# A change to a kernel

A Trainium2 kernel in raw Bass. Each change is traced through the code before it is run; then its result is given, and at the end why.

## The inputs

From the reference program:

~~~python
D_MODEL = 1024
BATCH = 1
SEQ = 2048
DEPTH = 1
CHUNK = 64
POOL_WIDTH = D_MODEL // 2
N_POOL_GROUPS = 4
POOL_GROUP = POOL_WIDTH // N_POOL_GROUPS
POOL_WINDOWS = (2, 4, 8, 16)
CONV_WIDTH = D_MODEL // 2
CONV_K = 3
N_BRANCHES = 2
N_EXPERTS = 64
TOP_K = 8
EXPERT_HIDDEN = 256
SHARED_HIDDEN = 256
ROUTED_SCALE = 2.5
ROW_BLOCK = 128
EPS = 1e-6
IN_COLS = POOL_WIDTH + 3 * CONV_WIDTH + N_BRANCHES * D_MODEL
kernel_name = "hybrid_pool_shortconv_moe_block"
_drawn_inputs = setup_inputs
def setup_inputs(seed: int = 0) -> dict:
    key = jax.random.key(seed)
    ks = jax.random.split(key, 24)
    f32 = jnp.float32
    nrm = lambda k, shape, fan_in: jax.random.normal(k, shape, f32) * (fan_in ** -0.5)
    d = D_MODEL
    return {
        "x": jax.random.normal(ks[0], (BATCH, SEQ, d), f32),
        "g_mix": 1.0 + 0.05 * jax.random.normal(ks[1], (d,), f32),
        "w_in": nrm(ks[2], (d, IN_COLS), d),
        "b_gate": 0.05 * jax.random.normal(ks[3], (N_BRANCHES * d,), f32),
        "w_pool_group": nrm(ks[4], (N_POOL_GROUPS, POOL_GROUP, POOL_GROUP), POOL_GROUP),
        "pool_scale": 1.0 + 0.1 * jax.random.normal(ks[5], (POOL_WIDTH,), f32),
        "w_pool_out": nrm(ks[6], (POOL_WIDTH, d), POOL_WIDTH),
        "conv_w": nrm(ks[7], (CONV_K, CONV_WIDTH), CONV_K),
        "w_conv_out": nrm(ks[8], (CONV_WIDTH, d), CONV_WIDTH),
        "w_o": nrm(ks[9], (d, d), d),
        "g_ffn": 1.0 + 0.05 * jax.random.normal(ks[10], (d,), f32),
        "w_router": nrm(ks[11], (d, N_EXPERTS), d),
        "router_bias": 0.01 * jax.random.normal(ks[12], (N_EXPERTS,), f32),
        "e_gate": nrm(ks[13], (N_EXPERTS, d, EXPERT_HIDDEN), d),
        "e_up": nrm(ks[14], (N_EXPERTS, d, EXPERT_HIDDEN), d),
        "e_down": nrm(ks[15], (N_EXPERTS, EXPERT_HIDDEN, d), EXPERT_HIDDEN),
        "s_gate": nrm(ks[16], (d, SHARED_HIDDEN), d),
        "s_up": nrm(ks[17], (d, SHARED_HIDDEN), d),
        "s_down": nrm(ks[18], (SHARED_HIDDEN, d), SHARED_HIDDEN),
        "g_final": 1.0 + 0.05 * jax.random.normal(ks[19], (d,), f32),
    }
def setup_inputs(seed=0):
    import zlib
    import numpy as np
    out = dict(_drawn_inputs(seed))
    spreads = {}
    factors = {}
    for name, (base, spread) in spreads.items():
        noise = np.random.default_rng([zlib.crc32(name.encode()), seed]).standard_normal(out[name].shape)
        drawn = base * np.exp(spread * noise) if base else spread * noise
        out[name] = __import__('jax').numpy.asarray(drawn.astype(out[name].dtype))
    for name, factor in factors.items():
        out[name] = (out[name] * factor).astype(out[name].dtype)
    return out
~~~

## The kernel

This version passes the check below. Parts that the changes do not touch are left out, as marked.

~~~python
from contextlib import ExitStack
from typing import NamedTuple
import numpy as np
import concourse.bass as bass
from concourse import mybir
F32 = mybir.dt.float32
F32R = mybir.dt.float32r
BF16 = mybir.dt.bfloat16
I32 = mybir.dt.int32
U32 = mybir.dt.uint32
ALU = mybir.AluOpType
ACT = mybir.ActivationFunctionType
AX = mybir.AxisListType
P = 128
D = 1024
S = 2048
KD = D // P
T = 512
NCH = S // T
TT = T // P
NT = S // P
G = 4
WINDOWS = (2, 4, 8, 16)
HALO = 16
MT = D // P
UNITS = 48
MERGE0, BACK0 = 4 * G, 4 * G + 3 * MT
NE = 64
TOPK = 8
H = 256
# ... lines 31 to 36 stand in the diff
NBT = (NB + P - 1) // P
LINE = 16
Q = 4
DQ = D // Q
TILES = 4
ROWS = S
LISTS = NE + 2
SHARED_LIST = NE + 1
PIECES = 6
class Slots(NamedTuple):
    quarters: object
    token: object
    weight: object
def wait(eng, sem, value):
    if isinstance(value, int) and value <= 0:
        return
    eng.wait_ge(sem, value)
def carry(eng, marks):
    eng.sem_inc(marks[eng.engine.name], 1)
def ds1(i):
    return bass.ds(i, 1)
def inverse_root(nc, pool, dst, src, minus_half):
    nc.gpsimd.tensor_scalar(dst, src, EPS, None, ALU.add)
    pool.drain()
    return nc.gpsimd.tensor_tensor(dst, dst, minus_half[:, :], ALU.pow)
def build(nc, x, units, wgroup, pool_scale, conv_w, b_gate, g_mix, g_ffn, g_final, w_router,
          router_bias, experts, inv_count, ident, tri, iotas, out):
    acc = nc.dram_tensor("acc", [S + P, D], F32, kind="Internal").ap()
    h2_dram = nc.dram_tensor("h2_dram", [S + P, D], F32, kind="Internal").ap()
    acc_odd = nc.dram_tensor("acc_odd", [S + P, D], F32, kind="Internal").ap()
    lists = nc.dram_tensor("lists", [LISTS * ROWS, 2], I32, kind="Internal").ap()
    with ExitStack() as ctx:
        def sem(name):
            return ctx.enter_context(nc.semaphore(name))
        marks = {n: sem(f"mark_{n}") for n in ("Pool", "PE", "DVE", "SP", "Activation")}
        table = ctx.enter_context(nc.sbuf_tensor("table", [1, 2 * NB + 2], I32))
        slots = Slots(ctx.enter_context(nc.sbuf_tensor("slot_quarters", [P, NBT * P, Q], I32)),
                      ctx.enter_context(nc.sbuf_tensor("slot_token", [P, NBT * P], F32)),
                      ctx.enter_context(nc.sbuf_tensor("slot_weight", [P, NBT * P], F32)))
        expert_raw = ctx.enter_context(nc.sbuf_tensor("expert_raw", [P, PIECES, D], F32))
        piece_in = [sem(f"piece_in{p}") for p in range(PIECES)]
        route(nc, sem, marks, table, slots, expert_raw, piece_in, experts, acc, acc_odd, h2_dram, lists, x, units,
              wgroup, pool_scale, conv_w, b_gate, g_mix, g_ffn, w_router, router_bias, inv_count, ident, tri, iotas)
        mixture(nc, sem, marks, table, slots, expert_raw, piece_in, (acc, acc_odd), h2_dram, experts, ident,
                g_final, out)
def route(nc, sem, marks, table, slots, expert_raw, piece_in, experts, acc, acc_odd, h2_dram, lists, x, units,
# ... lines 83 to 88 left out
    with ExitStack() as ctx:
        def sb(name, shape, dt=F32):
            return ctx.enter_context(nc.sbuf_tensor(name, shape, dt))
# ... lines 92 to 97 left out
        gffn = sb("gffn", [P, D])
# ... lines 99 to 107 left out
        raw = sb("raw", [P, 2, D])
# ... lines 109 to 121 left out
        x2 = sb("x2", [P, TT, D])
        h2 = sb("h2", [P, D])
        h2t = sb("h2t", [P, KD, P])
        junk = sb("junk", [P, D], BF16)
        YCOL, YTAIL = TT + 1, TT + 2
        mean = sb("mean", [P, YTAIL + TT])
        rstd = sb("rstd", [P, YTAIL + TT])
        minus_half = sb("minus_half", [P, 1])
# ... lines 130 to 154 left out
        tokid = sb("tokid", [P, NT], I32)
        pay = sb("pay", [P, TOPK, 2], I32)
        dest = sb("dest", [P, TOPK], I32)
        tail_pay = wg[:, 3, 0:2 * TT * TOPK].bitcast(I32).rearrange("p (i k two) -> p i k two", i=TT, two=2)
        tail_dest = wg[:, 3, 2 * TT * TOPK:3 * TT * TOPK].bitcast(I32).rearrange("p (i k) -> p i k", i=TT)
        blank = hot[:, 0:4, :].bitcast(I32).rearrange("p k (b two) -> p (k b) two", two=2)
        shared_list = hot[:, 4, 0:2 * (S // P)].bitcast(I32).rearrange("p (b two) -> p b two", two=2)
        nblk_i = bg[0:NE, 0:1].bitcast(I32)
# ... lines 163 to 168 left out
        end_i = bg[0:NE, 3:4].bitcast(I32)
        odd = bg[0:NE, 4:5]
        spread = h2t[:, KD - Q:KD, :]
        row_i = sb("row_i", [P, NBT], I32)
        block_list = raw[:, 0, 0:NBT * 2 * P].bitcast(I32).rearrange("p (t w) -> p t w", t=NBT)
        block_tok = raw[:, 1, 0:NBT * P].rearrange("p (t w) -> p t w", t=NBT)
        part_i = sb("part_i", [P, 1], I32)
# ... lines 176 to 246 left out
        def first_turned(i, half):
            bank = (proj[half] if i % 2 == 0 else banks[half][:, :])
# ... lines 249 to 257 left out
        def _(sp):
# ... lines 259 to 274 left out
            for dst, src in ((wg, wgroup), (icnt, inv_count), (pscale[:, 0:G], pool_scale), (cw, conv_w),
# ... lines 276 to 278 left out
                sp.dma_start(dst[tuple(slice(None) for _ in src.shape)], src).then_inc(const_in, 16)
            sp.dma_start(ones[:, :], iotas[0, :, 0:P]).then_inc(const_in, 16)
            load_units(0, 2, UNITS)
            with sp.Fori(0, NCH - 1) as b:
# ... lines 283 to 289 left out
                carry(sp, marks)
                sp.wait_ge(y_normed, c * TT)
                carry(sp, marks)
# ... lines 293 to 296 left out
            carry(sp, marks)
            sp.wait_ge(x_in[1], 16 * (NCH * TT // 2 - 1))
            carry(sp, marks)
# ... lines 300 to 306 left out
        def _(pool):
            def x_load(n, s):
                pool.wait_ge(x_turned, n - 1)
                carry(pool, marks)
                pool.dma_start(xin[s][:, :], x_tiles[ds1(n % NT)].rearrange("a p d -> p (a d)")
                               ).then_inc(x_in[s], 16)
            def x_norm(n, col):
                pool.wait_ge(x_mean, n + 1)
                carry(pool, marks)
                inverse_root(nc, pool, rstd[:, col:col + 1], mean[:, col:col + 1], minus_half
                             ).then_inc(x_rstd, 1)
            def y_norm(n, col=YCOL):
                pool.wait_ge(y_mean, n + 1)
                carry(pool, marks)
                inverse_root(nc, pool, rstd[:, col:col + 1], mean[:, col:col + 1],
                             minus_half).then_inc(y_rstd, 1)
            def scatter(n, dest=dest, pay=pay):
                pool.wait_ge(dest_ready, n + 2)
                carry(pool, marks)
# ... lines 326 to 329 left out
            nc.gpsimd.memset(minus_half[:, :], -0.5)
# ... lines 331 to 341 left out
            nc.gpsimd.iota(tokid[:, :], pattern=[[P, NT]], base=0, channel_multiplier=1
                           ).then_inc(rows_made, 1)
            pool.wait_ge(rows_made, 1)
            carry(pool, marks)
# ... lines 346 to 367 left out
            carry(pool, marks)
# ... lines 369 to 382 left out
            def tail_norm(q):
                col = slice(YTAIL + q, YTAIL + q + 1)
                pool.wait_ge(y_eps, q + 1)
                nc.gpsimd.tensor_tensor(rstd[:, col], mean[:, col], minus_half[:, :], ALU.pow).then_inc(y_rstd, 1)
# ... lines 387 to 392 left out
            pool.wait_ge(list_out, 16 * TOPK * NT + 16)
            for s in range(2):
                pool.wait_ge(x_in[s], 16 * (NCH * TT // 2 - 1))
            carry(pool, marks)
            pool.wait_ge(rows_ready, 1)
            carry(pool, marks)
# ... lines 399 to 404 left out
        def _(pe):
            def three(out_, sh, sl, vh, vl, first, last):
                nc.tensor.matmul(out_, sl, vh, start=first, stop=False)
                nc.tensor.matmul(out_, sh, vl, start=False, stop=False)
                return nc.tensor.matmul(out_, sh, vh, start=False, stop=last)
            def unit(u, k, out_):
                pe.wait_ge(unit_ready, u + 1)
                s = k % 2
                for kd in range(KD):
                    last = three(out_, uh[s][:, kd, :], ul[s][:, kd, :], hh[:, kd, :], hl[:, kd, :],
                                 kd == 0, kd == KD - 1)
                last.then_inc(unit_done, 1)
            def group(c, g):
# ... lines 418 to 421 left out
                three(ps_a[:, :], wgh[:, g, :], wgl[:, g, :], ph[:, :], pl[:, :], True, True
# ... lines 423 to 452 left out
            def front(c, before=None):
                u = c * UNITS
                pe.wait_ge(x_split, (c + 1) * TT)
                carry(pe, marks)
# ... lines 457 to 467 left out
                if before is not None:
                    pe.wait_ge(x2_added, c * 8 + 4)
                    carry(pe, marks)
                with pe.Fori(0, MT // 2) as i:
                    for d in range(2):
# ... lines 473 to 489 left out
                        for dst, vh, vl, k0 in ((ps_a, ah, al, 0), (ps_b, bh, bl, G)):
                            for g in range(G):
                                last = three(dst[:, :], uh[s][:, k0 + g, :], ul[s][:, k0 + g, :],
# ... lines 493 to 496 left out
            def back(c):
                u = c * UNITS + BACK0
                with pe.Fori(0, 2) as h:
                    for v in range(4):
# ... lines 501 to 505 left out
                        for i in range(TT):
# ... lines 507 to 510 left out
                            for kk in range(2):
                                kd = 2 * v + kk
                                tok = slice(i * P, (i + 1) * P)
                                last = three(banks[i][:, :], mh[:, kd, tok], ml[:, kd, tok],
                                             vh[:, kk, :], vl[:, kk, :], kd == 0, kd == KD - 1)
# ... lines 516 to 523 left out
            def tail(c):
                n = c * TT
                sums = [proj[0], proj[1], ps_a[:, :], ps_b[:, :]]
                def half(g, parts=range(4)):
                    i, h = TAIL_HALVES[g]
                    for v in parts:
# ... lines 530 to 538 left out
                        for kk in range(2):
                            kd = 2 * v + kk
                            tok = slice(i * P, (i + 1) * P)
                            last = three(sums[g % 4], mh[:, kd, tok], ml[:, kd, tok],
                                         vh[:, kk, :], vl[:, kk, :], kd == 0, kd == KD - 1)
                    if v == 3:
                        last.then_inc(half_done, 1)
                for v in range(4):
                    for g in range(3):
                        half(g, (v,))
                half(3)
                half(4)
                turn_y(n)
                half(5)
                router(n)
                turn_y(n + 1)
                half(6, (0, 1))
                count(n)
                half(6, (2, 3))
                router(n + 1)
                turn_y(n + 2)
                half(7)
# ... lines 561 to 607 left out
            for g in range(Q):
# ... lines 609 to 612 left out
        def _(act):
# ... lines 614 to 626 left out
            def square(src, col, signal):
                act.drain()
                nc.scalar.activation(junk[:, :], src, ACT.Square, scale=float(D) ** -0.5,
                                     accum_out=mean[:, col]).then_inc(signal, 1)
# ... lines 631 to 633 left out
            def y_square(i, added, col=YCOL):
# ... lines 635 to 637 left out
                carry(act, marks)
                square(src, slice(col, col + 1), y_mean)
# ... lines 640 to 652 left out
            def a_high(c, g):
                act.wait_ge(mixed_done, c * G + g + 1)
                copy(ah[:, g, :], ps_a[:, :], scale=pscale[:, g:g + 1]).then_inc(a_hi, 1)
# ... lines 656 to 693 left out
            def back(c):
                base = c * UNITS + BACK0
                with act.Fori(0, 2) as h:
                    for v in range(4):
# ... lines 698 to 700 left out
                        if v % 2 == 0:
# ... lines 702 to 704 left out
                            carry(act, marks)
                            square(xin[1 - s][:, :], bass.ds(h * 2 + s + 1, 1), x_mean)
            act.wait_ge(halo_zero, 1)
            nc.scalar.activation(junk[:, 0:HALO], uhalo[:, 0, :], ACT.Square)
# ... lines 709 to 712 left out
            for i in range(TT):
                act.wait_ge(first_in[i] if i < 2 else res_in, 16)
                carry(act, marks)
                square(x2[:, i, :], slice(i, i + 1), x_mean)
            for i in range(TT):
                act.wait_ge(x_turned, i + 1)
                for half in range(2):
                    last = copy(hh[:, 4 * half:4 * half + 4, i * P:(i + 1) * P], first_turned(i, half))
# ... lines 721 to 728 left out
            carry(act, marks)
            square(xin[0][:, :], slice(TT, TT + 1), x_mean)
# ... lines 731 to 759 left out
            act.wait_ge(h2_out, 16 * NT + 16)
        @block.vector
        def _(dve):
# ... lines 763 to 769 left out
            def x_scale(n, src, s, col):
                dve.wait_ge(x_rstd, n + 1)
                V.scalar_tensor_tensor(out=xin[s][:, :], in0=src, scalar=rstd[:, col],
                                       in1=gmix[:, :], op0=ALU.mult, op1=ALU.mult
# ... lines 774 to 778 left out
            def y_scale(i, n, col=YCOL):
# ... lines 780 to 783 left out
                V.scalar_tensor_tensor(out=h2[:, :], in0=src, scalar=rstd[:, col:col + 1],
                                       in1=gffn[:, :], op0=ALU.mult, op1=ALU.mult
                                       ).then_inc(y_normed, 1)
            def pool_group(c, g):
# ... lines 788 to 790 left out
                while width < w:
                    lo = 2 * width - 1 + (HALO - w)
                    V.tensor_tensor(win[turn][:, lo:], src[:, lo:], src[:, lo - width:HALO + T - width],
                                    ALU.add)
                    dve.drain()
                    src, width, turn = win[turn], 2 * width, 1 - turn
                V.scalar_tensor_tensor(out=pooled[:, :], in0=src[:, HALO:], scalar=1.0 / w,
                                       in1=ubuf[:, HALO:], op0=ALU.mult, op1=ALU.subtract)
                if isinstance(c, int) and c == 0:
                    dve.drain()
                    V.tensor_tensor(src[:, HALO:2 * HALO], src[:, HALO:2 * HALO], icnt[:, g, :], ALU.mult)
# ... lines 802 to 810 left out
            def a_low(c, g):
                dve.wait_ge(a_hi, c * G + g + 1)
                V.scalar_tensor_tensor(out=al[:, g, :], in0=ps_a[:, :], scalar=pscale[:, g:g + 1],
                                       in1=ah[:, g, :], op0=ALU.mult, op1=ALU.subtract
                                       ).then_inc(a_split, 1)
            def conv_cv(c, q):
# ... lines 817 to 819 left out
                V.tensor_tensor(cv[:, 2:], csb[:, :], proj[0], ALU.mult).then_inc(cv_done, 1)
                dve.drain()
                V.tensor_copy(cvhalo[:, q, :], cv[:, T:T + 2])
                V.tensor_scalar(tap, cv[:, 0:T], cw[:, q, 0:1], None, ALU.mult)
                for j in (1, 2):
                    dve.drain()
                    V.scalar_tensor_tensor(out=tap, in0=cv[:, j:j + T], scalar=cw[:, q, j:j + 1],
                                           in1=tap, op0=ALU.mult, op1=ALU.add)
                dve.drain()
            def conv_b(c, q):
                dve.wait_ge(unit_done, c * UNITS + 4 * q + 4)
                V.tensor_tensor(bcv, proj[1], tap, ALU.mult)
# ... lines 832 to 836 left out
            def choose(n, pay=pay, shared=True):
                dve.wait_ge(scored, n + 2)
                V.tensor_tensor(biased[:, :], sc[:, :], rbias[:, :], ALU.add)
# ... lines 840 to 850 left out
                V.tensor_tensor(hotx, hot[:, :, :], sc[:, None, :].to_broadcast([P, TOPK, NE]), ALU.mult)
                V.tensor_reduce(mask[:, :], hot[:, :, :].rearrange("p k e -> p e k"), AX.X, ALU.add
                                ).then_inc(masked, 1)
                dve.drain()
                V.tensor_reduce(w8[:, :], hotx, AX.X, ALU.add)
                dve.drain()
                V.tensor_reduce(den[:, :], w8[:, :], AX.X, ALU.add)
# ... lines 858 to 860 left out
                if shared:
                    dve.wait_ge(list_out, n * (16 * TOPK) + 16)
                V.tensor_copy(pay[:, :, 0], tokid[:, (slice(n, n + 1) if isinstance(n, int) else ds1(n))]
                              .to_broadcast([P, TOPK]))
                V.tensor_scalar(pay[:, :, :].bitcast(F32)[:, :, 1], w8[:, :], den[:, 0:1], SCALE,
                                ALU.mult, ALU.mult)
                dve.drain()
            def place(n, dest=dest):
                dve.wait_ge(ranked, n + 2)
                V.tensor_tensor(rank[:, :], banks[3][:, 0:NE], taken[:, :], ALU.add)
                dve.drain()
                V.tensor_tensor(taken[:, :], taken[:, :], banks[3][:, NE:2 * NE], ALU.add)
                V.tensor_tensor(total[:, :], total[:, :], banks[3][0:NE, 2 * NE:2 * NE + 1], ALU.add)
                V.tensor_tensor(hotx, hot[:, :, :], rank[:, None, :].to_broadcast([P, TOPK, NE]), ALU.mult)
                dve.drain()
                V.tensor_reduce(r8[:, :], hotx, AX.X, ALU.add)
                dve.drain()
                V.scalar_tensor_tensor(out=dest[:, :], in0=idxf[:, :], scalar=float(ROWS),
                                       in1=r8[:, :], op0=ALU.mult, op1=ALU.add).then_inc(dest_ready, 1)
                dve.drain()
            def front(c, before=None):
# ... lines 882 to 893 left out
                with dve.Fori(0, MT // 2) as i:
                    if before is not None:
                        y_scale(i, i + before * TT)
                    for d in range(2):
# ... lines 898 to 910 left out
                        V.tensor_tensor(m1, siga[:, :], ps_a[:, :], ALU.mult)
                        V.tensor_tensor(m2, sigb[:, :], ps_b[:, :], ALU.mult).then_inc(branches_read, 1)
                        dve.drain()
                        V.tensor_tensor(m1, m1, m2, ALU.add)
# ... lines 915 to 923 left out
            def back(c):
                base = c * UNITS + BACK0
                with dve.Fori(0, 2) as h:
                    for v in range(4):
# ... lines 928 to 930 left out
                        if v == 3:
                            dve.wait_ge(res_in, (c + 1) * 16)
                            for i in range(TT):
# ... lines 934 to 937 left out
                                part = x2[:, i, bass.ds(h * (D // 2), D // 2)]
                                V.tensor_tensor(part, part, banks[i][:, :], ALU.add
# ... lines 940 to 954 left out
            def first_low(i):
                dve.wait_ge(x_hi, i + 1)
                tok = slice(i * P, (i + 1) * P)
                for half in range(2):
                    ks = slice(4 * half, 4 * half + 4)
                    last = V.tensor_tensor(hl[:, ks, tok], first_turned(i, half), hh[:, ks, tok],
                                           ALU.subtract)
                last.then_inc(x_split, 1)
            for i in range(TT):
                if i >= 2:
                    dve.wait_ge(x_turned, i - 1)
                x_scale(i, x2[:, i, :], i % 2, slice(i, i + 1))
# ... lines 967 to 974 left out
            x_scale(TT, xin[0][:, :], 0, slice(TT, TT + 1))
# ... lines 976 to 990 left out
            def add_half(g):
                i, h = TAIL_HALVES[g]
                dve.wait_ge(half_done, g + 1)
                part = x2[:, i, h * (D // 2):(h + 1) * (D // 2)]
                V.tensor_tensor(part, part, sums[g % 4], ALU.add).then_inc(x2_added, 1)
            def tail_scale(q):
                col = slice(YTAIL + q, YTAIL + q + 1)
                dve.wait_ge(y_mean, n + q + 1)
                V.tensor_scalar(mean[:, col], mean[:, col], EPS, None, ALU.add).then_inc(y_eps, 1)
# ... lines 1000 to 1006 left out
            add_half(0)
            low(6)
            add_half(1)
            low(7)
            add_half(2)
            add_half(3)
            tail_scale(0)
            add_half(4)
            add_half(5)
# ... lines 1016 to 1018 left out
            add_half(6)
            tail_scale(2)
            tail_choose(1)
            add_half(7)
# ... lines 1023 to 1030 left out
            V.tensor_scalar(total[:, :], total[:, :], float(P - 1), None, ALU.add)
# ... lines 1032 to 1035 left out
            V.tensor_tensor(over[:, 0:NE], tri[0:NE, 0:NE], ident[0:NE, 0:NE], ALU.add)
# ... lines 1037 to 1045 left out
            V.tensor_tensor(odd[:, :], odd[:, :], ident[0:NE, NE - 1:NE], ALU.mult)
            dve.drain()
            V.tensor_tensor(bend[:, :], banks[0][0:NE, 0:1], odd[:, :], ALU.add)
            V.tensor_tensor(nblk[:, :], nblk[:, :], odd[:, :], ALU.add)
# ... lines 1050 to 1053 left out
            V.scalar_tensor_tensor(out=row_f, in0=eid_col, scalar=float(ROWS // P), in1=block_no,
                                   op0=ALU.mult, op1=ALU.add)
            V.tensor_scalar(past, eid_col, NE - 0.5, float(ROWS // P), ALU.is_ge, ALU.mult)
# ... lines 1057 to 1059 left out
            V.tensor_tensor(row_f, row_f, past, ALU.add)
            dve.drain()
            V.tensor_scalar(row_i[:, :], row_f, float(LISTS * ROWS // P - 1), None, ALU.min
# ... lines 1063 to 1066 left out
            V.tensor_scalar(eid_f[:, :], eid_ps, 1.0, None, ALU.add)
# ... lines 1068 to 1071 left out
            V.tensor_tensor(first_f[:, :], first_f[:, :], over[0:1, :], ALU.mult)
# ... lines 1073 to 1075 left out
            V.tensor_tensor(table[:, NB:2 * NB], first_f[:, :], eid_f[:, :], ALU.mult)
            V.tensor_copy(quarter[:, :], part_i[:, :])
            for g in range(Q):
                V.tensor_copy(spread[:, g, :].rearrange("p (q t) -> p q t", q=Q),
                              ident[:, None, g * (P // Q):(g + 1) * (P // Q)].to_broadcast([P, Q, P // Q]))
# ... lines 1081 to 1086 left out
            dve.wait_ge(tok_turned, 1)
            V.tensor_copy(slots.token[:, 0:NB], proj[0][:, 0:NB]).then_inc(tok_ready, 1)
            V.tensor_copy(slots.weight[:, 0:NB], proj[1][:, 0:NB])
            dve.wait_ge(tok_spread, 1)
            for g in range(Q):
                V.tensor_scalar(slots.quarters[:, 0:NB, g], banks[g][:, 0:NB], float(Q), quarter[:, 0:1],
                                ALU.mult, ALU.add)
            dve.drain()
def mixture(nc, sem, marks, table, slots, raw, piece_in, accs, h2_dram, experts, ident_in, g_final, out):
    acc_tiles = [a.rearrange("(n p) d -> n p d", p=P) for a in accs]
    out_tiles = out.rearrange("(n p) d -> n p d", p=P)
    h2_quarters = h2_dram.rearrange("r (q d) -> (r q) d", q=Q)
    KP = KD // 2
    PQ = P // Q
    with ExitStack() as ctx:
        def sb(name, shape, dt=F32):
            return ctx.enter_context(nc.sbuf_tensor(name, shape, dt))
# ... lines 1104 to 1109 stand in the diff
        xl = [sb(f"xl{s}", [P, KD, P], F32R) for s in range(2)]
        sg = sb("sg", [P, H])
        hid = sb("hid", [P, H])
        hth = [sb(f"hth{s}", [P, 2, P], F32R) for s in range(2)]
        htl = [sb(f"htl{s}", [P, 2, P], F32R) for s in range(2)]
        y = [sb(f"y{s}", [P, D]) for s in range(2)]
        tile_acc = [y[0], y[1], raw[:, 0, :], raw[:, 1, :]]
# ... lines 1117 to 1125 stand in the diff
        ps_h = ctx.enter_context(nc.psum_tensor("ps_h", [P, 2, P], F32))
        ps_y = [ctx.enter_context(nc.psum_tensor(f"ps_y{s}", [P, D], F32)) for s in range(2)]
        ident_ready = sem("ident_ready")
        gfin_in = sem("gfin_in")
        piece_hi = sem("piece_hi")
        piece_ready = sem("piece_ready")
        idx_ready = sem("idx_ready")
        xs_in = [sem(f"xs_in{s}") for s in range(2)]
        xs_turned = sem("xs_turned")
        xs_hi = sem("xs_hi")
        xs_split = sem("xs_split")
        gu_done = sem("gu_done")
        gate_sig = sem("gate_sig")
        hid_ready = sem("hid_ready")
        hid_turned = sem("hid_turned")
        hid_hi = sem("hid_hi")
        hid_split = sem("hid_split")
        down_done = sem("down_done")
        y_ready = sem("y_ready")
        y_out = [sem(f"y_out{s}") for s in range(2)]
# ... lines 1146 to 1152 stand in the diff
        block = ctx.enter_context(nc.Block())
        def pairs(eng):
            return eng.value_load(table[0:1, 2 * NB + 1:2 * NB + 2], min_val=NE,
                                  max_val=NBMAX // 2)
        def expert_of(eng, j):
            at = slice(j, j + 1) if isinstance(j, int) else ds1(j)
            return eng.value_load(table[0:1, at], min_val=0, max_val=NE)
        def opened(eng, j):
            return eng.value_load(table[0:1, bass.ds(j + NB, 1)], min_val=0, max_val=NE)
        @block.sync
        def _(sp):
            def load_expert(e):
                for p in range(PIECES):
                    wait(sp, piece_ready, (e - 1) * PIECES + p + 1)
                    src = experts[e] if isinstance(e, int) else experts[ds1(e % (NE + 1))].rearrange(
                        "a p f d -> p (a f) d")
                    sp.dma_start(raw[:, p, :], src[:, p, :]).then_inc(piece_in[p], 16)
            sp.dma_start(ident[:, :], ident_in).then_inc(ident_ready, 16)
            load_expert(1)
            sp.dma_start(gfin[:, :], g_final).then_inc(gfin_in, 16)
# ... lines 1173 to 1175 left out
                for d in (1, 2):
                    e = opened(sp, i * 2 + d)
                    with sp.If(e > 0):
                        load_expert(e + 1)
            for p in range(PIECES):
                sp.wait_ge(piece_in[p], 16 * (NE + 2))
            for s in range(2):
                sp.wait_ge(y_out[s], n * 16 + 16)
            carry(sp, marks)
            def load_tile(t):
                k = t % TILES
                if t >= TILES:
                    sp.wait_ge(tile_out[k], t // TILES * 16)
                sp.dma_start(tile_acc[k][:, :], acc_tiles[0][t]).then_inc(tile_in[k], 16)
                sp.dma_start(tile_odd[k], acc_tiles[1][t]).then_inc(tile_in[k], 16)
            for t in range(TILES):
# ... lines 1192 to 1197 stand in the diff
                for g in range(Q):
                    nc.gpsimd.indirect_dma_start(
                        xs[s][:, g * DQ:(g + 1) * DQ], None, h2_quarters,
                        bass.IndirectOffsetOnAxis(ap=gidx[s][:, g:g + 1], axis=0), **bound
                        ).then_inc(xs_in[s], 16)
            def gather_routed(s):
                gather(s, bounds_check=S * Q - 1, oob_is_err=False)
            def scatter(s):
                nc.gpsimd.indirect_dma_start(
                    accs[s], bass.IndirectOffsetOnAxis(ap=sidx[s][:, 0:1], axis=0), y[s][:, :], None,
                    bounds_check=S - 1, oob_is_err=False, compute_op=ALU.add).then_inc(y_out[s], 16)
            nc.gpsimd.memset(minus_half[:, :], -0.5)
            for j in range(6):
                if j == 2:
                    for s in range(2):
                        pool.dma_start(y[s][:, 0:P], h2_dram[S:S + P, 0:P]).then_inc(y_out[s], 16)
                pool.wait_ge(idx_ready, j + 1)
                if j >= 2:
                    pool.wait_ge(xs_turned, j - 1)
                    gather_routed(j % 2)
                else:
                    gather(j % 2)
            n = pairs(pool)
            with pool.Fori(0, n) as i:
                for d in (1, 2):
                    s = d % 2
                    pool.wait_ge(y_ready, i * 2 + (d + 2))
                    pool.wait_ge(y_out[1 - s], i * 16 + 16)
                    carry(pool, marks)
                    scatter(1 - s)
                    pool.wait_ge(idx_ready, i * 2 + (d + 6))
# ... lines 1229 to 1247 stand in the diff
                nc.tensor.matmul(out_, sl, vh, start=first, stop=False)
                nc.tensor.matmul(out_, sh, vl, start=False, stop=False)
                return nc.tensor.matmul(out_, sh, vh, start=False, stop=last)
            def piece(slot, p):
                if isinstance(slot, int):
                    return wh[:, slot * PIECES + p, :], wl[:, slot * PIECES + p, :]
                return tuple(w[:, ds1(slot * PIECES + p), :].rearrange("q a f -> q (a f)")
                             for w in (wh, wl))
            def gate_up(j, s, e):
                pe.wait_ge(xs_split, j + 1)
                wait(pe, hid_ready, j - 1)
                slot = e % 2
                for p in range(KP):
                    if p in (0, KP - 1) or isinstance(j, int) and j == 0:
                        ready = p + 1 if isinstance(j, int) and j == 0 or p else KP - 1
                        pe.wait_ge(piece_ready, e * PIECES + ready)
                    ph_, pl_ = piece(slot, p)
                    for b in range(2):
                        kd = 2 * p + b
                        last = three(ps_gu[s][:, :], xh[s][:, kd, :], xl[s][:, kd, :],
                                     ph_[:, b * 512:(b + 1) * 512], pl_[:, b * 512:(b + 1) * 512],
                                     kd == 0, kd == KD - 1)
                last.then_inc(gu_done, 1)
            def down(j, s, e, shared=None):
                pe.wait_ge(hid_split, j + 1)
                if shared is None or shared < 2:
                    pe.wait_ge(y_ready, j + 1)
                else:
# ... lines 1276 to 1281 stand in the diff
                        last = three(ps_y[s][:, b * 512:(b + 1) * 512], hth[s][:, kk, :],
                                     htl[s][:, kk, :], ph_[:, b * 512:(b + 1) * 512],
                                     pl_[:, b * 512:(b + 1) * 512], kk == 0, kk == 1)
                last.then_inc(down_done, 1)
            def turn_hidden(j):
                pe.wait_ge(hid_ready, j + 1)
                wait(pe, hid_split, j)
                for kk in range(2):
                    last = nc.tensor.transpose(ps_h[:, kk, :], hid[:, kk * P:(kk + 1) * P], ident[:, :])
                last.then_inc(hid_turned, 1)
            pe.wait_ge(ident_ready, 16)
            pe.sem_inc(down_done, 1)
            n = pairs(pe)
            gate_up(0, 0, 0)
            turn_hidden(0)
            gate_up(1, 1, expert_of(pe, 1))
            with pe.Fori(0, n) as i:
# ... lines 1299 to 1306 left out
            for t in range(NT):
                down(n * 2 + t, t % 2, NE, t)
                if t + 1 < NT:
                    turn_hidden(n * 2 + (t + 1))
                if t + 2 < NT:
                    gate_up(n * 2 + (t + 2), t % 2, NE)
        @block.scalar
        def _(act):
            def copy(dst, src, **kw):
                return nc.scalar.activation(dst, src, ACT.Copy, **kw)
            def pieces_hi(e, lo, hi, j):
                if lo < KP:
                    wait(act, gu_done, j)
                if hi > KP:
                    act.wait_ge(down_done, j + 1)
# ... lines 1322 to 1335 left out
            def hidden_high(j, s):
                act.wait_ge(hid_turned, j + 1)
                act.wait_ge(down_done, j)
                copy(hth[s][:, :, :], ps_h[:, :, :]).then_inc(hid_hi, 1)
            def output(j, s, added):
                act.wait_ge(down_done, j + 2)
                act.wait_ge(y_out[s], added)
                copy(sidx[s][:, :], slots.token[:, ds1(j)])
                copy(y[s][:, :], ps_y[s][:, :], scale=slots.weight[:, ds1(j)]).then_inc(y_ready, 1)
# ... lines 1345 to 1353 left out
            with act.Fori(0, n) as i:
                for d in (1, 2):
# ... lines 1356 to 1360 left out
                    with act.If(before > 0):
                        pieces_hi(before, 3, KP, j)
                    hidden_high(j, s)
                    output(j - 1, 1 - s, i * 16 + 16)
                    with act.If(before > 0):
                        pieces_hi(before, KP, PIECES, j - 1)
                    e = opened(act, j)
                    with act.If(e > 0):
                        pieces_hi(e, 0, 3, j)
            def square(t):
                s, k = t % 2, t % TILES
                act.wait_ge(z_added, t + 1)
                wait(act, z_rstd, t - 1)
                carry(act, marks)
                act.drain()
                nc.scalar.activation(junk[:, :], tile_acc[k][:, :], ACT.Square, scale=float(D) ** -0.5,
                                     accum_out=mean[:, s:s + 1]).then_inc(z_mean, 1)
            def load_rows(t):
                s = t % 2
                act.wait_ge(xs_turned, n * 2 + (t - 1))
                carry(act, marks)
                for q in range(Q):
# ... lines 1383 to 1399 stand in the diff
            def pieces_lo(e, lo, hi):
                for p in range(lo, hi):
                    dve.wait_ge(piece_hi, e * PIECES + (p + 1))
                    at = (e % 2) * PIECES + p
                    h_, l_ = (w[:, at, :] if isinstance(at, int) else w[:, ds1(at), :].rearrange(
                        "q a f -> q (a f)") for w in (wh, wl))
                    V.tensor_tensor(l_, raw[:, p, :], h_, ALU.subtract).then_inc(piece_ready, 1)
            def x_turn(j, s, filled, signal=xs_in):
                dve.wait_ge(signal[s], filled)
                V.transpose(xt[s][:, :].rearrange("p (k g t) -> p g k t", k=KD, g=Q),
                            xs[s][:, :].rearrange("p (g k t) -> p g k t", g=Q, k=KD)).then_inc(xs_turned, 1)
            def x_index(j, s):
                at = slots.quarters[:, j, :] if isinstance(j, int) else slots.quarters[
                    :, ds1(j), :].rearrange("p a q -> p (a q)")
                V.tensor_copy(gidx[s][:, :], at).then_inc(idx_ready, 1)
            def x_low(j, s):
                dve.wait_ge(xs_hi, j + 1)
# ... lines 1417 to 1419 left out
            def hidden(j, s):
                dve.wait_ge(gate_sig, j + 1)
                wait(dve, hid_turned, j)
                V.tensor_tensor(hid[:, :], ps_gu[s][:, 0:H], sg[:, :], ALU.mult)
                dve.drain()
                V.tensor_tensor(hid[:, :], hid[:, :], ps_gu[s][:, H:2 * H], ALU.mult
                                ).then_inc(hid_ready, 1)
            def hidden_low(j, s):
                dve.wait_ge(hid_hi, j + 1)
                V.tensor_tensor(htl[s][:, :, :], ps_h[:, :, :], hth[s][:, :, :], ALU.subtract
# ... lines 1430 to 1447 left out
            dve.wait_ge(gfin_in, 16)
            n = pairs(dve)
            with dve.Fori(0, n) as i:
                for d in (1, 2):
                    j = i * 2 + d
                    s = d % 2
                    hidden(j, s)
                    x_low(j + 2, s)
                    before = opened(dve, j - 1)
                    with dve.If(before > 0):
                        pieces_lo(before, 3, KP)
                    hidden_low(j, s)
                    x_turn(j + 3, 1 - s, i * 64 + (192 if d == 1 else 192))
                    x_index(j + 5, 1 - s)
                    with dve.If(before > 0):
                        pieces_lo(before, KP, PIECES)
# ... lines 1464 to 1485 stand in the diff
                if t + 3 < NT:
                    if t + 3 < AHEAD:
# ... lines 1488 to 1502 stand in the diff
    rows = lambda v: np.ascontiguousarray(np.broadcast_to(v.reshape(1, -1), (P, v.size)))
    slices = lambda w: w.reshape(-1, P, w.shape[1]).transpose(1, 0, 2)
    def column(w, m):
        return slices(w)[:, :, m * P:(m + 1) * P]
    w_in = a["w_in"]
    o = [0, G, 2 * G, 3 * G, 4 * G, 4 * G + MT]
    units = []
    for q in range(G):
        units += [column(w_in, o[n] + q) for n in (0, 2, 3, 1)]
    for m in range(MT):
        units += [column(w_in, o[4] + m), column(w_in, o[5] + m),
                  np.concatenate([column(a["w_pool_out"], m), column(a["w_conv_out"], m)], axis=1)]
    wo = slices(a["w_o"])
    for h in range(2):
        for v in range(4):
            units.append(wo[:, 2 * v:2 * v + 2, h * 512:(h + 1) * 512])
    units = np.stack([u.reshape(P, D) for u in units])
    def quarters(w):
        return w.reshape(Q, KD, P // Q, w.shape[1]).transpose(0, 2, 1, 3).reshape(P, KD, w.shape[1])
    def expert(gate, up, down):
        gu = np.concatenate([quarters(gate), quarters(up)], axis=2).reshape(P, KD // 2, D)
        return np.concatenate([gu, slices(down)], axis=1)
    experts = np.empty((NE + 1, P, PIECES, D), np.float32)
# ... lines 1526 to 1533 left out
    return {
        "x": a["x"].reshape(S, D),
# ... lines 1536 to 1551 left out
def kernel(**inputs):
# ... lines 1553 to 1558 left out
    out = nc.dram_tensor("out", (S, D), F32, kind="ExternalOutput").ap()
    build(nc, out=out, **args)
    r = run_bass_kernel_spmd(nc, [arrays], core_ids=[0])
    return r.results[0]["out"].reshape(1, S, D)
~~~

## The check

Each version is built for the chip and then run in the instruction-level simulator with its race detector on. The run must end, and the outputs must be finite and agree with the reference within bounds. A version can fail by a data race, a semaphore race, a deadlock, NaN or inf, wrong values, a read of memory that it has not written, or a refusal by the build. The simulator fills memory that was never written with NaN and refuses most reads of bytes that still belong to an earlier tile.

## Change 1, to the kernel above

~~~diff
--- before.py
+++ after.py
@@ -31,6 +31,7 @@
 SCALE = 2.5
 EPS = 1e-6
 SHARED_BLOCKS = S // P
+EARLY = 8
 AHEAD = 6
 NBMAX = S * TOPK // P + 2 * NE - 8
 NB = NBMAX + AHEAD
@@ -1104,6 +1105,8 @@
         ident = sb("eye2", [P, P])
         wh = sb("expert_hi", [P, 2 * PIECES, D], F32R)
         wl = sb("expert_lo", [P, 2 * PIECES, D], F32R)
+        gidx = [sb(f"gidx{s}", [P, Q], I32) for s in range(2)]
+        sidx = [sb(f"sidx{s}", [P, 1], I32) for s in range(2)]
         xs = [sb(f"xs{s}", [P, D]) for s in range(2)]
         xt = [sb(f"xt{s}", [P, D]) for s in range(2)]
         xh = [sb(f"xh{s}", [P, KD, P], F32R) for s in range(2)]
@@ -1117,9 +1120,7 @@
         tile_odd = [raw[:, 2 + k, :] for k in range(TILES)]
         gfin = sb("gfin", [P, D])
         junk = sb("junk2", [P, D], BF16)
-        gidx = [sb(f"gidx{s}", [P, Q], I32) for s in range(2)]
-        sidx = [sb(f"sidx{s}", [P, 1], I32) for s in range(2)]
-        mean = sb("mean2", [P, 2])
+        mean = sb("mean2", [P, 3])
         rstd = sb("rstd2", [P, 2])
         minus_half = sb("minus_half2", [P, 1])
         ps_gu = [ctx.enter_context(nc.psum_tensor(f"ps_gu{s}", [P, 512], F32)) for s in range(2)]
@@ -1146,7 +1147,9 @@
         rows_in = [sem(f"rows_in{s}") for s in range(2)]
         tile_in = [sem(f"tile_in{k}") for k in range(TILES)]
         tile_out = [sem(f"tile_out{k}") for k in range(TILES)]
+        last_out = sem("last_out")
         z_added = sem("z_added")
+        z_eps = sem("z_eps")
         z_mean = sem("z_mean")
         z_rstd = sem("z_rstd")
         z_normed = sem("z_normed")
@@ -1192,6 +1195,14 @@
                 load_tile(t)
             for t in range(TILES, NT):
                 load_tile(t)
+            sp.wait_ge(z_normed, NT - 1)
+            sp.dma_start(out_tiles[NT - 2], tile_acc[(NT - 2) % TILES][:, :]).then_inc(last_out, 16)
+            for h in range(2):
+                half = slice(h * (D // 2), (h + 1) * (D // 2))
+                sp.wait_ge(z_normed, NT + h)
+                sp.dma_start(out_tiles[NT - 1][:, half], tile_acc[(NT - 1) % TILES][:, half]
+                             ).then_inc(last_out, 16)
+            sp.wait_ge(last_out, 48)
         @block.gpsimd
         def _(pool):
             def gather(s, **bound):
@@ -1229,19 +1240,24 @@
                     pool.wait_ge(xs_turned, i * 2 + (d + 4))
                     carry(pool, marks)
                     gather_routed(1 - s)
-            def finish(t):
-                s, k = t % 2, t % TILES
-                pool.wait_ge(z_mean, t + 1)
-                carry(pool, marks)
-                inverse_root(nc, pool, rstd[:, s:s + 1], mean[:, s:s + 1], minus_half
-                             ).then_inc(z_rstd, 1)
+            def tile_root(t):
+                s = t % 2
+                pool.wait_ge(z_eps, t + 1)
+                nc.gpsimd.tensor_tensor(rstd[:, s:s + 1], mean[:, s:s + 1], minus_half[:, :], ALU.pow
+                                        ).then_inc(z_rstd, 1)
+            def store(t):
+                k = t % TILES
                 pool.wait_ge(z_normed, t + 1)
                 carry(pool, marks)
                 pool.dma_start(out_tiles[t], tile_acc[k][:, :]).then_inc(tile_out[k], 16)
-            for t in range(NT):
-                finish(t)
+            pool.drain()
+            for t in range(NT - 2):
+                tile_root(t)
+                store(t)
+            tile_root(NT - 2)
+            tile_root(NT - 1)
             for k in range(TILES):
-                pool.wait_ge(tile_out[k], NT // TILES * 16)
+                pool.wait_ge(tile_out[k], (NT - 2 - k + TILES - 1) // TILES * 16)
         @block.tensor
         def _(pe):
             def three(out_, sh, sl, vh, vl, first, last):
@@ -1276,6 +1292,15 @@
                     pe.wait_ge(z_added, shared - 1)
                 pe.wait_ge(piece_ready, e * PIECES + PIECES)
                 slot = e % 2
+                if shared == NT - 1:
+                    for b in range(2):
+                        for kk in range(2):
+                            ph_, pl_ = piece(slot, KP + kk)
+                            last = three(ps_y[s][:, b * 512:(b + 1) * 512], hth[s][:, kk, :],
+                                         htl[s][:, kk, :], ph_[:, b * 512:(b + 1) * 512],
+                                         pl_[:, b * 512:(b + 1) * 512], kk == 0, kk == 1)
+                        last.then_inc(down_done, 1)
+                    return
                 for kk in range(2):
                     ph_, pl_ = piece(slot, KP + kk)
                     for b in range(2):
@@ -1383,17 +1408,31 @@
                     act.dma_start(xs[s][q * PQ:(q + 1) * PQ, :].rearrange("p (g d) -> p g d", g=Q),
                                   h2_dram[t * P:(t + 1) * P, q * DQ:(q + 1) * DQ].rearrange(
                                       "(g p) d -> p g d", g=Q)).then_inc(rows_in[s], 16)
+            def square_half(h):
+                t = NT - 1
+                k = t % TILES
+                act.wait_ge(z_added, NT + h)
+                if h == 0:
+                    act.wait_ge(z_rstd, t - 1)
+                carry(act, marks)
+                act.drain()
+                half = slice(h * (D // 2), (h + 1) * (D // 2))
+                nc.scalar.activation(junk[:, half], tile_acc[k][:, half], ACT.Square, scale=float(D) ** -0.5,
+                                     accum_out=mean[:, 1 + h:2 + h]).then_inc(z_mean, 1)
             for t in range(1, NT):
+                if t >= EARLY:
+                    square(t - 2)
                 gate_sigmoid(n * 2 + t, t % 2)
                 if t + 2 < NT:
                     x_high(n * 2 + (t + 2), t % 2)
                 hidden_high(n * 2 + t, t % 2)
-                if t >= 2:
+                if 2 <= t < EARLY:
                     square(t - 2)
                 if t + AHEAD - 1 < NT:
                     load_rows(t + AHEAD - 1)
             square(NT - 2)
-            square(NT - 1)
+            for h in range(2):
+                square_half(h)
         @block.vector
         def _(dve):
             V = nc.vector
@@ -1464,22 +1503,42 @@
                     e = opened(dve, j)
                     with dve.If(e > 0):
                         pieces_lo(e, 0, 3)
-            def add_tile(t):
-                s, k = t % 2, t % TILES
+            def sum_tile(t):
+                k = t % TILES
                 dve.wait_ge(tile_in[k], (t // TILES + 1) * 32)
                 V.tensor_tensor(tile_acc[k][:, :], tile_acc[k][:, :], tile_odd[k], ALU.add)
+            def add_shared(t):
+                s, k = t % 2, t % TILES
                 dve.drain()
                 dve.wait_ge(down_done, n * 2 + (t + 2))
                 V.tensor_tensor(tile_acc[k][:, :], tile_acc[k][:, :], ps_y[s][:, :], ALU.add
                                 ).then_inc(z_added, 1)
-            def scale_tile(t):
+            def add_half(h):
+                t = NT - 1
+                half = slice(h * (D // 2), (h + 1) * (D // 2))
+                acc_half = tile_acc[t % TILES][:, half]
+                dve.wait_ge(down_done, n * 2 + (t + 2 + h))
+                V.tensor_tensor(acc_half, acc_half, ps_y[t % 2][:, half], ALU.add).then_inc(z_added, 1)
+            def add_eps(t):
+                s = t % 2
+                dve.wait_ge(z_mean, t + 1)
+                V.tensor_scalar(mean[:, s:s + 1], mean[:, s:s + 1], EPS, None, ALU.add).then_inc(z_eps, 1)
+            def scale(t, cols):
                 s, k = t % 2, t % TILES
                 dve.wait_ge(z_rstd, t + 1)
-                V.scalar_tensor_tensor(out=tile_acc[k][:, :], in0=tile_acc[k][:, :], scalar=rstd[:, s:s + 1],
-                                       in1=gfin[:, :], op0=ALU.mult, op1=ALU.mult
+                V.scalar_tensor_tensor(out=tile_acc[k][:, cols], in0=tile_acc[k][:, cols],
+                                       scalar=rstd[:, s:s + 1], in1=gfin[:, cols], op0=ALU.mult, op1=ALU.mult
                                        ).then_inc(z_normed, 1)
             for t in range(1, NT):
+                if t >= EARLY:
+                    add_shared(t - 2)
                 hidden(n * 2 + t, t % 2)
+                if 3 <= t < EARLY:
+                    add_eps(t - 3)
+                if t == EARLY:
+                    add_eps(t - 3)
+                if t >= EARLY:
+                    add_eps(t - 2)
                 if t + 2 < NT:
                     x_low(n * 2 + (t + 2), t % 2)
                 hidden_low(n * 2 + t, t % 2)
@@ -1488,15 +1547,27 @@
                         x_turn(n * 2 + (t + 3), (t + 3) % 2, n * 64 + ((t + 3) // 2 + 1) * 64)
                     else:
                         x_turn(n * 2 + (t + 3), (t + 3) % 2, (t + 3 - AHEAD) // 2 * 64 + 64, rows_in)
-                if t >= 2:
-                    add_tile(t - 2)
-                if t >= 3:
-                    scale_tile(t - 3)
-            add_tile(NT - 2)
-            scale_tile(NT - 3)
-            add_tile(NT - 1)
-            scale_tile(NT - 2)
-            scale_tile(NT - 1)
+                if 2 <= t < EARLY:
+                    sum_tile(t - 2)
+                    add_shared(t - 2)
+                if 3 <= t <= EARLY:
+                    scale(t - 3, slice(0, D))
+                if EARLY <= t < NT - 1:
+                    scale(t - 2, slice(0, D))
+                if t >= EARLY - 1:
+                    sum_tile(t - 1)
+            sum_tile(NT - 1)
+            add_shared(NT - 2)
+            scale(NT - 3, slice(0, D))
+            add_eps(NT - 2)
+            add_half(0)
+            add_half(1)
+            dve.wait_ge(z_mean, NT + 1)
+            V.tensor_scalar(mean[:, 1:2], mean[:, 1:2], mean[:, 2:3], EPS, ALU.add, ALU.add
+                            ).then_inc(z_eps, 1)
+            scale(NT - 2, slice(0, D))
+            for h in range(2):
+                scale(NT - 1, slice(h * (D // 2), (h + 1) * (D // 2)))
 def lay_out(x, g_mix, w_in, b_gate, w_pool_group, pool_scale, w_pool_out, conv_w, w_conv_out, w_o,
             g_ffn, w_router, router_bias, e_gate, e_up, e_down, s_gate, s_up, s_down, g_final):
     a = {k: np.asarray(v) for k, v in locals().items()}
~~~

### Trace

1. Hunks in diff order.
- `EARLY = 8` is added.
- `gidx`, `sidx` are allocated before `xs`; `mean` grows to `[P, 3]`.
- New semaphores `last_out`, `z_eps`.
- SP stores tile 14 whole and tile 15 in halves after `z_normed` waits, then waits `last_out` 48.
- Pool: `finish` splits into `tile_root` (waits `z_eps`, pow only) and `store`; adds `pool.drain()`; 14 stores; new `tile_out` totals.
- PE: `down` for `shared == 15` increments `down_done` once per half of `ps_y[1]`.
- ACT: `square_half` into `mean[:, 1]`, `mean[:, 2]`; `square(t - 2)` moves to the trip's start for t ≥ 8.
- DVE: `add_tile` splits into `sum_tile` and `add_shared`; new `add_half`, `add_eps`, `scale`; new order and tail.

2. Allocation move. `gidx` (16 B) and `sidx` (4 B) now land on other bytes, and later tensors shift slightly. `x_index` writes `gidx[s]` before `idx_ready`, which Pool waits on. `output` writes `sidx[s]` before the copy that carries `y_ready`. Whether the new addresses overlap tensors of `route` still in use depends on allocation lines that are left out. Growth is 4 B.

3. Counts, NT = 16, tile numbers.
- `sum_tile`: t=2..7 gives 0..5; `t >= 7` gives 6..14; tail 15. At t=7 the order is sum 5, add 5, scale 4, sum 6.
- `add_shared`: 0..5, then t=8..15 gives 6..13, tail 14, two halves. `z_added` = 17.
- `square`: 0..5, 6..13, 14, two halves. `z_mean` = 17.
- `add_eps`: t=3..7 gives 0..4; t=8 gives 5 and 6; t=9..15 gives 7..13; tail 14; final combine. `z_eps` = 16, and `tile_root` runs 16 times.
- `scale`: t=3..8 gives 0..5; t=8..14 gives 6..12; tail 13, 14, 15 twice. `z_normed` = 17.
Every series rises by one per tile, so value t+1 names tile t. SP waits 15, 16, 17: tile 14, half 0, half 1. All are reachable.

4. `tile_out` totals. Pool stores 0..13. `(14 - k + 3) // 4` gives 4, 4, 3, 3; slots 0 and 1 have 4 stores, slots 2 and 3 have 3. `load_tile(14)` waits `tile_out[2] >= 48`, which is tiles 2, 6, 10. `last_out` has three DMAs and one wait for the full 48, so no partial count can meet it.

5. Deadlock through loads? `sum_tile(t - 1)` needs store(t-5), hence scale(t-5). At t=7, sum 6 needs scale 2 (t=5). At t=15, sum 14 needs scale 10 (t=12). `sum_tile(15)` needs scale 11. All lie earlier in the DVE stream. Pool's store(t) follows root(t), which scale(t) needs anyway.

6. Deadlock among PE, ACT, DVE at t=8. DVE `add_shared(6)` waits `down_done >= 2n+8`. With the initial `sem_inc`, block 2n+t gives 2n+t+2, so this is down(6), needing `hid_split` of block 6 from trip 6. ACT `square(6)` waits `z_added >= 7` and `z_rstd >= 5`; root(4) needs eps(4) from trip 7 and store(3), scale 3 from trip 6. `gate_sigmoid(8)` follows, then DVE `hidden(8)`. PE order is down(6), turn(7), gate_up(8), down(7), turn(8). down(7) waits `z_added >= 6`, from trip 7. `add_eps(5)`, `add_eps(6)` find both squares already issued. scale(5) needs root(5) after store(4); scale(6) needs root(6) after store(5), which needs scale(5), issued just before. No cycle forms.
At t=9, `square(7)` needs `z_rstd >= 6`, met at trip 8. down(8) needs `z_added >= 7`, and precedes turn(9).
Early trip t=3: `add_eps(0)` waits square(0), at the end of ACT trip 2, needing `add_shared(0)` from DVE trip 2.

7. Tail deadlock? `add_shared(14)` needs down(14), needing `z_added >= 13`. scale(13) needs root(13): eps(13) from trip 15, store(12) from trip 14. `add_eps(14)` needs `square(14)`: `z_added >= 15`, `z_rstd >= 13`, both met. `add_half(0)` needs down(15): `z_added >= 14`, `hid_split` from trip 15. `square_half(0)` waits `z_added >= 16`, `z_rstd >= 14`. Pool runs root(14), root(15) with no store between, so scale(14) coming late blocks nothing.

8. `mean` column reuse. square(t) writes `mean[s]` after `z_rstd >= t-1`, root(t-2), which waited on eps(t-2). eps(t) waits `z_mean >= t+1`; root(t) waits `z_eps`. `square_half(0)` writes column 1 after root(13). Column 2 is written only by `square_half(1)` and read after `dve.wait_ge(z_mean, NT + 1)`. How `accum_out` starts on an unwritten column the Trainium skill does not say; it describes the sum as formed in the engine's accumulator, so the old SBUF value is not shown to be read.

9. `rstd` reuse. Can root(t) overwrite `rstd[s]` before scale(t-2) has read it? For t ≤ 14, store(t-2) precedes on Pool with `z_normed >= t-1`. root(15) writes `rstd[1]`, read by scale(13), and Pool never waits `z_normed >= 14`... store(13) does: `range(NT - 2)` ends at 13 and waits `z_normed >= 14`, before root(14) and root(15). That closes it.

10. Neighbours on DVE. The Trainium skill, "VectorE: DVE Perf Modes", warns that a same-engine read after write is unsafe without a semaphore.
- `sum_tile` then `add_shared`: `dve.drain()` opens `add_shared`.
- `sum_tile(15)` then `add_half`: `add_shared(14)` lies between and drains first.
- `add_shared(t)` then `scale(t)`: chain `z_added`, `z_mean`, `z_eps`, `z_rstd`.
- `add_half(0)` and `add_half(1)` touch disjoint columns, and so do the two final scales.
- The combine is ordered after root(13) through `z_mean`.
`add_shared` reads one PSUM input, which is legal; the combine takes one fp32 pointer scalar and one immediate.

11. PSUM. `ps_y[1]` is 1024 fp32, two banks. `add_half(0)` waits 2n+17 and reads columns 0:512 while PE writes 512:1024. The Trainium skill, "PSUM — Partial Sum Buffer", makes collisions per bank and quadrant. Preceding tensors are whole banks (`ps_gu` 2 KiB each) and `ps_h` at 1 KiB; the passing matmuls already write each 512-column half as one output, which must fit one bank, so the halves are separate banks. `add_half(1)` waits 2n+18, the second increment. MATMULs complete in order, so `last` covers each half. Each half has its own `kk == 0` start. Overwrite of `ps_y[1]` waits `z_added >= 14`, tile 13. `hidden_high` waits at most 2n+15, below the doubled count.

12. Removed Pool code. The `carry` before `inverse_root` and its inner drain go; `pool.drain()` now orders the `minus_half` memset before the pow, and each root directly follows its own wait. `junk` writes keep `act.drain()`. `tile_odd[k]` reload waits `tile_out[k]`, downstream of `sum_tile`. SP's stores follow their waits; tile 14 and 15 slots are not reloaded.

13. Values. Halves scaled by D^-0.5 sum to the mean square; `mean1 + mean2 + EPS` is then raised to -0.5, as before.

14. Weighing. No printed line gives a fault. The riskiest new access is `add_half(0)` reading `ps_y[1][:, 0:512]` during PE's second half, closed by `dve.wait_ge(down_done, n * 2 + (t + 2 + h))` with the per-half increment. The moved allocation stays unseen. A pass is forecast.

Verdict before the run: it passes the check (chance of passing: 80 in 100).

### Result

The version passed the check. It also gave the right result on a Trainium2 chip.

## Why change 1 passed

A near version failed with a data race:

~~~text
RaceCondition: Single-core race (core 0)
READ(minus_half2) without proper synchronization with prior op WRITE(minus_half2) which is Pool instruction #248, but this READ is only synchronized with Pool instructions through #247.
Prior Instruction I-6196 :  PL Memset out=[dt.float32@minus_half2_set:[[1, 128], [1, 1]]] mode=Const constant=3204448256 
Current Instruction I-6358 :  PL TensorTensor wait:S[z_eps]>=1 out=[dt.float32@rstd2_set:[[2, 128], [1, 1]]] in=[dt.float32@mean2_set:[[3, 128], [1, 1]], dt.float32@minus_half2_set:[[1, 128], [1, 1]]] op=AluOpType.pow  update:S[z_rstd]++1
  F
~~~

From that version to this one:

~~~diff
--- before.py
+++ after.py
@@ -1251,4 +1251,5 @@
                 carry(pool, marks)
                 pool.dma_start(out_tiles[t], tile_acc[k][:, :]).then_inc(tile_out[k], 16)
+            pool.drain()
             for t in range(NT - 2):
                 tile_root(t)
~~~

The exposed place is the first `tile_root`, whose `nc.gpsimd.tensor_tensor(..., minus_half[:, :], ALU.pow)` reads `minus_half`, written once by `nc.gpsimd.memset(minus_half[:, :], -0.5)` on the same engine. That memset increments no semaphore. Before the change, `finish` called `inverse_root`, whose `pool.drain()` stood between the memset and every pow. The change moves the EPS add to DVE and drops that call, and the drain goes with it.

The wait left on the pow is `z_eps`. By the message, that wait covers Pool's instructions only through #247, the one before the memset. The added `pool.drain()` before `for t in range(NT - 2)` restores the order.

The near version lacks that one line, and its message names the pair: I-6196, the Memset of `minus_half2`, is Pool instruction #248, and I-6358, the pow with `wait:S[z_eps]>=1`, is synchronized "only ... through #247". The deciding rule comes from that message: program order on Pool does not order a write before a later read; a wait or a drain must. The Trainium skill, "GPSIMD Engine Reference", states that consecutive Pool instructions are no barrier between Q7 cores, but for partitions that a different core wrote. Here each core reads its own 16 partitions and the whole expert loop lies between, so the checker is stricter than that page. The near version on a chip: not run.

The trace in hindsight. The forecast was right. Step 12 decided it: "`pool.drain()` now orders the `minus_half` memset before the pow". Step 14 named `add_half(0)` as riskiest; the near version points to the drain instead.

Step 3's "Every series rises by one per tile" holds only through tile 14: tile 15 adds two to `z_added`, `z_mean` and `z_normed`, as the step's own totals of 17 show. Step 9 contains a false clause: "Pool never waits `z_normed >= 14`". `store(13)` waits for 14, as the step itself then corrects.

Step 2 rested on left-out allocation lines. Step 8 rested on a guess about `accum_out` into the unwritten column 2. Step 11 inferred the bank placement of `ps_y[1]` from what the passing matmuls write. The pass in the simulator and the right result on the chip show no fault from any of the three in this version.

To carry over. When a helper call is replaced by a shorter inline form, list the drains and waits inside the helper, and check each remaining read, including same-engine reads of a constant set once by a memset, for a wait or drain that still orders it.
